# A change to a kernel

A Trainium2 kernel in Tile. Each change is traced through the code before it is run; then its result is given, and at the end why.

## The inputs

From the reference program:

~~~python
D_MODEL = 1024
BATCH = 1
SEQ = 256
DEPTH = 2
HEAD_DIM = 64
GROUP_HEADS = 4
GROUP_WIDTH = GROUP_HEADS * HEAD_DIM
N_GROUPS = 4
D_MIX = N_GROUPS * GROUP_WIDTH
NSA_HEADS = GROUP_HEADS
GDN_HEADS = GROUP_HEADS
MLSTM_HEADS = GROUP_HEADS
CMP_STRIDE = 16
CMP_BLOCK = 2 * CMP_STRIDE
CMP_HIDDEN = 256
SLC_BLOCK = 64
N_SLC = 16
N_LOCAL_SLC = 2
WINDOW = 512
Q_BLOCK = 128
FORCE = 1e6
N_BUCKETS = 32
MAX_DISTANCE = 128
SC_WIDTH = 3
GDN_CONV = 4
GDN_CHUNK = 64
MLSTM_CHUNK = 64
D_FF = 2816
N_SUBLAYERS = 3
EPS = 1e-6
D_IN = sum(s for _, s in IN_LAYOUT)
N_META = 16
N_EVEN = (DEPTH + 1) // 2
N_ODD = DEPTH // 2
LRU_WIDTH = D_MODEL // 2
LRU_HEADS = 4
LRU_HEAD_DIM = LRU_WIDTH // LRU_HEADS
CONV_WIDTH = 4
LRU_C = 8.0
MLA_HEADS = 8
MLA_NOPE = 64
MLA_ROPE = 32
MLA_V = 64
MLA_Q_RANK = D_MODEL // 4
MLA_KV_RANK = D_MODEL // 8
ATTN_BLOCK = 128
EVEN_IN = 2 * LRU_WIDTH + MLA_Q_RANK + MLA_KV_RANK + MLA_ROPE
EVEN_MIX = LRU_WIDTH + MLA_HEADS * MLA_V
RET_HEADS = 4
def setup_inputs(seed=0):
    out = dict(first_inputs(seed))
    for name, value in second_inputs(seed + 1).items():
        if name != "x":
            out[name + "_2"] = value
    return out
def setup_inputs(seed=0):
    import zlib
    import numpy as np
    out = dict(_drawn_inputs(seed))
    spreads = {}
    factors = {'norm_g': 3.759,
     'b_in': 3.134,
     'q_norm_g': 8.0,
     'k_norm_g': 8.0,
     'cmp_pos': 2.871,
     'gdn_A_log': 3.621,
     'gdn_norm_g': 8.0,
     'mlstm_norm_g': 8.0,
     'mix_norm_g': 7.314,
     'ev_conv_b_2': 3.943,
     'ev_b_rg_a_2': 47.018,
     'ev_b_rg_x_2': 26.474,
     'ev_q_norm_g_2': 8.0,
     'ev_kv_norm_g_2': 8.0}
    for name, (base, spread) in spreads.items():
        noise = np.random.default_rng([zlib.crc32(name.encode()), seed]).standard_normal(out[name].shape)
        drawn = base * np.exp(spread * noise) if base else spread * noise
        out[name] = jnp.asarray(drawn.astype(out[name].dtype))
    for name, factor in factors.items():
        out[name] = (out[name] * factor).astype(out[name].dtype)
    return out
~~~

## The kernel

This version passes the check below. Parts that the changes do not touch are left out, as marked.

~~~python
import math
from contextlib import ExitStack
import numpy as np
import concourse.bass as bass
import concourse.tile as tile
from concourse import mybir
F32 = mybir.dt.float32
F32R = mybir.dt.float32r
AF = mybir.ActivationFunctionType
ALU = mybir.AluOpType
AX = mybir.AxisListType
PSUM = bass.MemoryType.PSUM
DRAM = bass.MemoryType.DRAM
P = 128
D = 1024
T = 256
KD = 8
FT = 22
EPS = 1e-6
# ... lines 20 to 30 stand in the diff
    b = w[k0 * P:k1 * P][:, cols]
    n = b.shape[1]
    return np.ascontiguousarray(b.reshape(k1 - k0, P, n).transpose(1, 0, 2)).reshape(P, -1)
def colvec(v):
    return np.ascontiguousarray(v.reshape(-1, P).T)
class Plan:
    def __init__(self):
        self.chunks = []
        self.cols = []
        self.rows = []
    def chunk(self, key, a):
        self.chunks.append((key, a))
    def col(self, key, a):
        assert a.shape[0] == P
        self.cols.append((key, a.reshape(P, -1)))
    def row(self, key, a):
        self.rows.append((key, a.reshape(-1)))
class Banks:
    def __init__(self, pool, **names):
        self.pool, self.names = pool, names
        self.at = dict.fromkeys(names, 0)
    def tile(self, shape, dtype, name, bufs=None):
        tags = self.names[name]
        tag = tags[self.at[name] % len(tags)]
        self.at[name] += 1
        return self.pool.tile(shape, dtype, name=name, tag=f"banks_{tag}", bufs=1 if tag in "xy" else 2)
# ... lines 57 to 63 stand in the diff
            self.chunk[k] = (o, n)
            o += P * n
        self.keep = ctx.enter_context(tc.tile_pool(name="keep", bufs=1))
        self.wp = ctx.enter_context(tc.tile_pool(name="wp", bufs=1))
        self.pp = ctx.enter_context(tc.tile_pool(name="pp", bufs=1, space=PSUM))
        self.ones = self.keep.tile([P, P], F32, name="ones")
        nc.vector.memset(self.ones, 1.0)
        self.eps = {}
        for e in (EPS, EPS2):
            c = self.keep.tile([P, 1], F32, name=f"eps{len(self.eps)}")
# ... lines 74 to 86 stand in the diff
            o += c
        self.rows_ap, self.row_at, o = rows_ap, {}, 0
        for k, c in rows:
            self.row_at[k] = (o, c)
            o += c
    def col(self, k, i=None, n=1):
        o, c = self.col_at[k]
        return self.cols[:, o:o + c] if i is None else self.cols[:, o + i:o + i + n]
    def load_rows(self, pool, first, last):
        o = self.row_at[first][0]
        n = sum(self.row_at[last]) - o
        self.row0 = o
        self.rows = pool.tile([P, n], F32, name="rows")
        self.nc.sync.dma_start(self.rows, bass.AP(tensor=self.rows_ap.tensor, offset=self.rows_ap.offset + o,
                                                  ap=[[0, P], [1, n]]))
    def row(self, k):
        o, c = self.row_at[k]
        return self.rows[:, o - self.row0:o - self.row0 + c]
    def raw(self, key, pool, name, bufs):
        o, n = self.chunk[key]
        t = pool.tile([P, n], F32, name=name, bufs=bufs)
        with self.tc.issue_after(self.last(mybir.EngineType.SP)) if self.in_order else ExitStack():
            self.nc.sync.dma_start(t, bass.AP(tensor=self.stream.tensor, offset=self.stream.offset + o,
                                              ap=[[n, P], [1, n]]))
        return t
    def last(self, engine):
        return next(i for i in reversed(self.nc.cur_bb.bb.instructions) if i.engine == engine)
    def split(self, src, hi, lo, pool=False):
        self.nc.scalar.activation(hi, src, AF.Copy)
        (self.nc.gpsimd if pool else self.nc.vector).tensor_tensor(lo, src, hi.bitcast(F32), op=ALU.subtract)
    def weights(self, key, pool=False, raw=None):
        n = self.chunk[key][1]
        if raw is None:
            raw = self.raw(key, self.wp, "wraw", WRAW)
        hi = self.wp.tile([P, n], F32R, name="whi", bufs=4)
        lo = self.wp.tile([P, n], F32R, name="wlo", bufs=4)
        self.split(raw, hi, lo, pool)
        return hi, lo
    def mm(self, ps, w, x, kw, start, stop):
        wh, wl = w
        xh, xl = x
        nc = self.nc
        nc.tensor.matmul(ps, wh[:, kw], xh, start=start, stop=False)
# ... lines 130 to 145 stand in the diff
        self.mod.update(zip(rows, ts))
        for m in range(8):
            for t, (l, j) in zip(ts, rows):
                w = self.raw(f"ada{l}_{j}_{m}", pool, name, bufs)
                if piecewise and j % 3 == 0:
                    nc.gpsimd.tensor_tensor(w, w, self.cond, op=ALU.mult)
                    nc.scalar.activation(w, w, AF.Copy, accum_out=t[:, m:m + 1])
                else:
                    with ExitStack() if piecewise else self.tc.issue_after(self.last(mybir.EngineType.DVE)):
                        nc.vector.scalar_tensor_tensor(w, w, 1.0, self.cond, op0=ALU.mult, op1=ALU.mult,
                                                       accum_out=t[:, m:m + 1])
                if piecewise or m == 7:
                    n = slice(m, m + 1) if piecewise else slice(0, 8)
                    o = self.col_at[f"adab{l}"][0] + 8 * j
                    c, b = t[:, n], self.cols[:, o:o + 8][:, n]
                    s, kind = divmod(j, 3)
                    if kind == 1:
                        g = self.col(f"g{l}_{s}")
                        if m == 0 or not piecewise:
                            bg = pool.tile([P, 8], F32, name="bg", bufs=2)
                            nc.vector.scalar_tensor_tensor(bg, self.cols[:, o:o + 8], 1.0, g, op0=ALU.add, op1=ALU.mult)
                        if piecewise:
                            nc.vector.scalar_tensor_tensor(c, c, g[:, n], bg[:, n], op0=ALU.mult, op1=ALU.add)
                        else:
                            nc.vector.tensor_tensor(c, c, g, op=ALU.mult)
                            nc.vector.tensor_tensor(c, c, bg, op=ALU.add)
                    else:
                        nc.vector.tensor_tensor(c, c, b, op=ALU.add)
# ... lines 174 to 179 stand in the diff
        nc.scalar.activation(s, self.x[m], AF.Square)
        if m == 0:
            self.sqa = s
        elif m < 7:
            nc.gpsimd.tensor_tensor(self.sqa, self.sqa, s, op=ALU.add)
        else:
            self.sq7 = s
    def sum_squares(self, st):
        self.nc.tensor.matmul(st, self.ones, self.sqa, start=True, stop=False)
        self.nc.tensor.matmul(st, self.ones, self.sq7, start=False, stop=True)
        with self.ln_exp():
            self.rstd = self.rstd_of(st, T, 1.0 / D, EPS)
    def scaled(self, m, l, s):
# ... lines 193 to 199 stand in the diff
                                       op0=ALU.mult, op1=ALU.subtract)
    def shift(self, m, l, s):
        hi, lo = self.early
        self.split(self.mod[l, 3 * s][:, m:m + 1].to_broadcast([P, 2]), hi[:, m, T:], lo[:, m, T:])
    def early_products(self, ws, ps, st, at=3):
        n = ps[0].shape[-1]
        for k in range(KD):
            for w, p in zip(ws, ps):
                self.mm(p, w, [a[:, 0:n] for a in self.u[k]], slice(k * P, (k + 1) * P), k == 0, k == KD - 1)
            if k == at:
                self.sum_squares(st)
    def product(self, ps, w, x, width=P):
        for k in range(KD):
            self.mm(ps, w, x[k], slice(k * width, (k + 1) * width), k == 0, k == KD - 1)
        return ps
    def ln_exp(self):
        if self.foreign:
# ... lines 217 to 220 left out
    def rstd_of(self, ps, n, scale, eps, name="rstd"):
        nc = self.nc
        r = self.work.tile([P, n], F32, name=name, bufs=1)
        nc.scalar.activation(r, ps, AF.Ln, bias=self.eps[eps], scale=scale)
        nc.scalar.activation(r, r, AF.Exp, scale=-0.5)
        return r
    def open1(self, ctx):
        self.keep1 = ctx.enter_context(self.tc.tile_pool(name="keep1", bufs=1))
        self.work = ctx.enter_context(self.tc.tile_pool(name="work1", bufs=2))
        self.early = [a[:, :, 0:T + 2] for a in (self.vhi, self.vlo)]
        self.u = [tuple(a[:, k] for a in self.early) for k in range(KD)]
    def constants1(self, cst_ap, where):
        nc = self.nc
        t = self.keep1.tile([P, cst_ap.shape[1]], F32, name="cst")
        nc.sync.dma_start(t, cst_ap)
        self.cst = {k: t[:, o:o + w] for k, (o, w) in where.items()}
    def norm(self):
        nc, hp = self.nc, self.hp
        A, Bc = self.mod[self.l, 4], self.mod[self.l, 3]
        self.h = []
        for k in range(KD):
            t = self.work.tile([P, T], F32, name="nt", bufs=3)
            nc.vector.scalar_tensor_tensor(t, self.x[k], A[:, k:k + 1], self.rstd, op0=ALU.mult, op1=ALU.mult)
            hi = hp.tile([P, T], F32R, name=f"hhi{k}")
            lo = hp.tile([P, T], F32R, name=f"hlo{k}")
            nc.scalar.activation(hi, t, AF.Identity, bias=Bc[:, k:k + 1])
            nc.vector.scalar_tensor_tensor(lo, t, Bc[:, k:k + 1], hi.bitcast(F32), op0=ALU.add, op1=ALU.subtract)
# ... lines 248 to 266 stand in the diff
        if following:
            self.scaled(m, *following)
# ... lines 269 to 287 stand in the diff
            def gated(m, t, b):
                self.foreign = nc.scalar.activation(t[0], t[0], AF.Silu, bias=b[0])
# ... lines 290 to 374 stand in the diff
        nc.gpsimd.memset(tab, NEG)
        nc.sync.dma_start(tab[0:32, :], t5_ap)
        onehot = sb.tile([33, 384], F32, name="onehot")
# ... lines 378 to 384 stand in the diff
        nc = self.nc
        self.bt = self.keep1.tile([P, 4, T], F32, name="bt")
        self.bc = self.keep1.tile([P, 2, 4, 16], F32, name="bc")
        d = dr.tile([P, 4, 384], F32, name="bdram")
        nc.sync.dma_start(d, self.bv)
        nc.sync.dma_start(self.bt, bass.AP(tensor=d.tensor, offset=d.offset + 127, ap=[[1535, P], [384, 4], [1, T]]))
# ... lines 391 to 395 left out
    def mixer(self, l, ada_jobs=()):
        nc, tc = self.nc, self.tc
        psum = Banks(self.pp, pa="b", pc="c", acc="xy", pd="d")
        with tc.tile_pool(name=f"mx{l}", bufs=1) as mx, tc.tile_pool(name=f"mh{l}", bufs=1) as hp:
# ... lines 400 to 403 left out
            for a, n in ((1, "pa"), (0, "acc"), (2, "acc")):
                ps = self.early_ps[a] = [psum.tile([P, T + 2], F32, name=n, bufs=2) for _ in range(2)]
                keys = [f"wc_{l}_{2 * a + f}" for f in range(2)]
                if a == 1:
                    self.early_products([self.weights(k, True) for k in keys], ps, psum.tile([P, T], F32, name="pc"))
# ... lines 409 to 418 left out
    def weave(self, streams):
        live = [[start, pace, g, None] for g, start, pace in streams]
        while live:
            s = min((s for s in live if s[3] is None or s[3] in self.ready), key=lambda s: s[0])
            at = s[0]
# ... lines 424 to 433 left out
    def outputs(self):
# ... lines 435 to 440 left out
        def products(ks, ms):
            for k in ks:
                if k not in ahead:
                    ahead[k] = self.weights(f"wo_{l}_{k}")
            for m in ms:
                for k in ks:
                    self.mm(acc[m // 2][:, m % 2], ahead[k], self.y[k], slice(m * P, (m + 1) * P),
                            k == OUT_ORDER[0] and m % 2 == 0, k == OUT_ORDER[-1] and m % 2 == 1)
        acc = [bank("acc") for _ in range(2)]
# ... lines 450 to 496 left out
        ps = self.proj(f"wa_{l}_3", True)
# ... lines 498 to 508 left out
        ps = [self.psum.tile([P, 384], F32, name="acc", bufs=2) for _ in range(2)]
# ... lines 510 to 545 left out
        ps = [self.psum.tile([P, 512], F32, name="acc", bufs=2) for _ in range(2)]
# ... lines 547 to 581 left out
        ps = self.early_ps[3]
# ... lines 583 to 587 left out
        ps = self.psum.tile([P, 2, 28], F32, name="pc", bufs=2)
# ... lines 589 to 599 left out
        ps = self.psum.tile([P, T], F32, name="acc", bufs=2)
        return self.product(ps, self.weights(key, pool), self.h)
    def proj_tok(self, keys, ps, pool=False):
# ... lines 603 to 662 left out
        ps = big([P, 2, 2, 8])
# ... lines 664 to 687 left out
        ps = big([P, 2, T])
# ... lines 689 to 713 left out
        bg = self.t([P, 2, 4], "cbg")
# ... lines 715 to 726 left out
        nc.vector.tensor_tensor(kbg, psk, self.heads_b(bg), op=ALU.mult)
# ... lines 728 to 732 left out
        wide = [self.c2([P, 2, 4, 64], f"cwide{a}") for a in range(2)]
# ... lines 734 to 753 left out
        ps = big([P, 2, 4, 64])
# ... lines 755 to 860 left out
        ps = big([P, 2, 2, 64])
# ... lines 862 to 881 left out
        ps = big(bb)
# ... lines 883 to 894 left out
        ps = big([P, 2, 4, 4])
# ... lines 896 to 931 left out
        ps = big(bb)
# ... lines 933 to 935 left out
        nc.vector.tensor_tensor(wt, ps, r4, op=ALU.add)
        nc.scalar.activation(wt, wt, AF.Exp)
        ps = big(bb)
# ... lines 939 to 945 left out
        nc.vector.tensor_tensor(sT, ps, wt, op=ALU.mult)
        yield
        ps = big(bb)
# ... lines 949 to 1001 left out
    def compress(self):
# ... lines 1003 to 1017 left out
        for b in range(2):
# ... lines 1019 to 1036 left out
            if b == 0:
# ... lines 1038 to 1041 left out
                ks = self.t([P, 16], "akcs")
# ... lines 1043 to 1060 left out
    def nsa(self):
# ... lines 1062 to 1084 left out
        keys = {(0, 0): kn[0:64], (0, 1): kx[64:128], (1, 0): kx[0:64], (1, 1): kn[64:128]}
# ... lines 1086 to 1107 left out
        for t in range(2):
# ... lines 1109 to 1118 left out
            for b in range(2):
                pt = None
                for hh in range(4):
# ... lines 1122 to 1128 left out
                    nc.scalar.activation(p[:, 0:n], p[:, 0:n], AF.Exp, bias=nmx[:, b, t, hh:hh + 1], scale=-1.0,
                                         accum_out=sm[:, 1 + b, t, hh:hh + 1])
# ... lines 1131 to 1156 left out
        ps = big([P, 2, T])
# ... lines 1158 to 1170 left out
    def weigh(self, w, sums, t, b):
        nc = self.nc
        nc.vector.tensor_scalar(w, sums, 1e-30, None, op0=ALU.max)
        nc.vector.reciprocal(w, w)
        nc.vector.tensor_tensor(w, w, self.sig[:, t, b:12:3], op=ALU.mult)
    def short_conv(self):
        nc, l = self.nc, self.l
        big = self.bank("acc")
# ... lines 1179 to 1181 left out
        ps = big([P, T])
        for f in range(2):
            nc.tensor.matmul(ps, self.ones, sq[:, f], start=f == 0, stop=f == 1)
        r = self.d2([P, T], "br")
        nc.scalar.activation(r, ps, AF.Ln, bias=self.eps[EPS], scale=1.0 / 256)
        nc.scalar.activation(r, r, AF.Exp, scale=-0.5)
# ... lines 1188 to 1194 stand in the diff
OUT_ORDER = (2, 3, 6, 7, 0, 1, 4, 5)
IN_LAYOUT = (
    ("a_q", 256), ("a_k_cmp", 64), ("a_v_cmp", 64), ("a_k_slc", 64), ("a_v_slc", 64), ("a_k_win", 64), ("a_v_win", 64),
    ("a_gate", 12), ("b_b", 256), ("b_c", 256), ("b_x", 256), ("c_q", 256), ("c_k", 256), ("c_v", 256),
# ... lines 1199 to 1201 left out
def in_cols(*parts):
    at, o = {}, 0
    for n, w in IN_LAYOUT:
        at[n] = (o, w)
        o += w
    out = []
    for p in parts:
        if isinstance(p, str):
            o, w = at[p]
# ... lines 1211 to 1223 left out
def plan_mixer(pl, inp, l):
# ... lines 1225 to 1232 left out
    for k in range(0, KD, 2):
        pl.chunk(f"wta_{l}_{k}", blocks(w, k, k + 2, AV_COLS + in_cols("d_v")))
    for b, kv in enumerate("kv"):
        w1, w2 = inp[f"cmp_{kv}_w1"][l], inp[f"cmp_{kv}_w2"][l]
        for r in range(0, 16, 4):
            pl.chunk(f"w1_{l}_{b}_{r}", blocks(w1, r, r + 4, slice(None)))
        pl.chunk(f"w2c_{l}_{b}", blocks(np.concatenate([w2, w2], 1) if b == 0 else w2, 0, 2, slice(None)))
# ... lines 1240 to 1243 left out
    for k in range(0, KD, 2):
        pl.chunk(f"wtb_{l}_{k}", blocks(w, k, k + 2, in_cols("c_z", "d_o")))
    for f in range(2):
        for z in (1, 2, 0):
            put(f"wb_{l}_{f}_{z}", F_TILES[14 + 3 * f + z])
    for k in OUT_ORDER:
# ... lines 1250 to 1255 stand in the diff
def plan_ffn(pl, inp, l, s):
# ... lines 1257 to 1263 stand in the diff
    for m in range(KD):
# ... lines 1265 to 1270 stand in the diff
            pl.col(f"g{l}_{s}", colvec(inp["norm_g"][l, s]))
        b = inp["b_in"][l]
        pl.col(f"bF{l}", np.stack([b[c] for c in F_TILES], 1))
        pl.col(f"qg{l}", np.tile(inp["q_norm_g"][l], 2)[:, None])
        pl.col(f"kg{l}", np.tile(inp["k_norm_g"][l], 2)[:, None])
        pl.col(f"pos{l}", colvec(inp["cmp_pos"][l].reshape(-1)))
        pl.col(f"gcw{l}", inp["gdn_conv_w"][l].reshape(4, 6, P).transpose(2, 1, 0))
        pl.col(f"scw{l}", inp["sc_conv_w"][l].reshape(3, 2, P).transpose(2, 1, 0))
        pl.col(f"mixg{l}", inp["mix_norm_g"][l].reshape(4, P).T)
        pl.row(f"bsc{l}", b[SC_COLS])
        pl.row(f"bsc2_{l}", np.concatenate([inp["gdn_dt_bias"][l], inp["mlstm_f_bias"][l]]))
# ... lines 1282 to 1293 left out
def constants():
# ... lines 1295 to 1327 left out
    t5 = np.ascontiguousarray(oh[0:33], np.float32)
    return pack(c) + (t5,)
TN = 272
TOK = ((0, 128), (128, 256), (256, 272))
EVEN_ORDER = "g0 k0 q0 q1 g1 K a0 c0 a1 a2 c1 q2 a3 c2 r1 r2 q3 a4 a5 c3 r0 g2 a6 r3 g3 F a7".split()
EVEN_POOL = (7, 8, 9, 10, 11)
BUFS = {"acc": 4, "tr": 2}
ALPHA = 4.0 ** 0.25
MLA_SCALE = 96.0 ** -0.5
EVEN_BANKS = dict(acc="bby", out="bbydd")
class Block2(Block1):
    def open2(self, ctx, cst_ap, where):
        nc, tc = self.nc, self.tc
        keep = ctx.enter_context(tc.tile_pool(name="keep2", bufs=1))
        self.work = ctx.enter_context(tc.tile_pool(name="work2", bufs=2))
        self.v = [(self.vhi[:, k], self.vlo[:, k]) for k in range(KD)]
# ... lines 1344 to 1357 stand in the diff
        nc = self.nc
        n = self.z[m].shape[1]
        z, g = self.z[m], self.ln[0][:, m:m + 1]
        nc.vector.tensor_tensor(z, z, self.provisional, op=ALU.subtract)
        if m == 0 and self.v:
            gb = [c[:, :, None] for c in self.ln]
            for i in range(2):
                self.split(gb[i], self.vhi[:, :, n + i:n + i + 1], self.vlo[:, :, n + i:n + i + 1])
        if self.v:
            hi, lo = self.v[m]
            nc.scalar.activation(hi[:, 0:n], z, AF.Copy, scale=g)
            nc.vector.scalar_tensor_tensor(lo[:, 0:n], z, g, hi[:, 0:n].bitcast(F32), op0=ALU.mult, op1=ALU.subtract)
# ... lines 1370 to 1380 left out
        elif m in (5, 6):
# ... lines 1382 to 1401 left out
    def moments(self, tile):
        nc = self.nc
        n = self.z[0].shape[1]
        ps = [tile([P, n]) for _ in range(2)]
# ... lines 1406 to 1409 left out
        self.mean, self.rstd = (w.tile([P, n], F32, name=k, bufs=1) for k in ("mean2", "rstd"))
        v = w.tile([P, n], F32, name="var", bufs=1)
        nc.scalar.activation(v, ps[1], AF.Square, scale=1.0 / D)
        nc.scalar.activation(self.mean, ps[1], AF.Copy, scale=1.0 / D)
# ... lines 1414 to 1417 left out
    def normed_z(self, hp=None):
        nc = self.nc
        g, b = self.ln
        mean, rstd = self.mean, self.rstd
# ... lines 1422 to 1433 left out
    def ahead(self, psum, key, o, moments=None):
        nc = self.nc
        n = self.z[0].shape[1]
        ps = psum.tile([P, n - o + 2], F32, name="acc", bufs=4)
# ... lines 1438 to 1447 left out
    def dense(self, psum, key, x, n, pool=False, name="acc"):
        ps = psum.tile([P, n], F32, name=name)
# ... lines 1450 to 1455 left out
    def mlp(self, l, n, out_ap=None):
        nc, tc = self.nc, self.tc
        psum = Banks(self.pp, acc="dc", st="b", tr="xy")
        with tc.tile_pool(name=f"qg{l}", bufs=1) as gp:
            g = []
            pair = lambda shape: psum.tile(shape, F32, name="st", bufs=2)
            for m in range(32):
                a, shift = self.ahead(psum, f"m1_{l}_{m}", 0, pair if m == 0 else None)
                if m == 0:
                    steps = self.normed_z()
# ... lines 1466 to 1468 left out
                hi = gp.tile([P, n], F32R, name=f"ghi{m}")
                lo = gp.tile([P, n], F32R, name=f"glo{m}")
# ... lines 1471 to 1485 left out
    def even(self, hp, h):
        nc, tc, c = self.nc, self.tc, self.cst
        psum = Banks(self.pp, o="x", s="c", t="d", **EVEN_BANKS)
        with tc.tile_pool(name="ex", bufs=1) as ex:
            def t(shape, name, bufs=1):
                return ex.tile(shape, F32, name=name, bufs=bufs)
            def acc(shape):
                return psum.tile(shape, F32, name="acc")
# ... lines 1494 to 1498 left out
            for first, n, g in ((0, 2, "qng"), (2, 1, "kvng")):
# ... lines 1500 to 1510 left out
                for j in range(n):
                    nc.vector.scalar_tensor_tensor(v[:, j], v[:, j], self.col(g, j), r, op0=ALU.mult, op1=ALU.mult)
                    hi = ex.tile([P, TN], F32R, name=f"lhi{first + j}")
# ... lines 1514 to 1679 left out
    def odd(self, hk, cst_ap, where):
        nc, tc = self.nc, self.tc
        psum = Banks(self.pp, acc="bbxy", b="dc")
        with tc.tile_pool(name="ox", bufs=1) as ox:
# ... lines 1684 to 1787 left out
    def store(self, pieces, psum, sb, out_ap):
        nc = self.nc
        ps = psum.tile([P, 2, 2], F32, name="st")
        sums = ((self.sq, self.sq7), (self.sd, self.z[7]))
        ones = self.ones[:, 0:1]
# ... lines 1793 to 1815 left out
def plan_even(pl, inp):
# ... lines 1817 to 1827 left out
    def query(q):
        uq = inp["ev_w_uq_2"][0]
        parts = []
# ... lines 1831 to 1887 left out
    return np.arange(TN, dtype=np.float32)[:, None] * inv.astype(np.float32)[None, :]
def pack(c):
    where, o, parts = {}, 0, []
    for k, a in c.items():
        a = np.asarray(a, np.float32).reshape(P, -1)
        where[k] = (o, a.shape[1])
# ... lines 1894 to 1906 left out
def constants3():
# ... lines 1908 to 1910 left out
    for hd in range(4):
        lg = math.log(1.0 - 2.0 ** (-5.0 - hd))
        for i, (t0, t1) in enumerate(TOK):
            q0 = max(0, t0 - 16)
            d = (np.arange(q0, T) + 16)[None, :] - np.arange(t0, t0 + P)[:, None]
            c[f"dec{i}_{hd}"] = np.where(d >= 0, np.exp(lg * np.maximum(d, 0)), 0.0) / 16.0
    return pack(c)
def second(b, cst2, where2, cst3, where3, out_ap):
    nc, tc = b.nc, b.tc
    with ExitStack() as ctx:
        b.open2(ctx, cst2, where2)
        hk = ctx.enter_context(tc.tile_pool(name="hk", bufs=1))
        with tc.tile_pool(name="yk", bufs=1) as yk:
            b.even(yk, b.h)
# ... lines 1925 to 1959 stand in the diff
    plan_cols2(pl, inp)
    for l in range(2):
        for j in range(9):
# ... lines 1963 to 1971 left out
def kernel(**inputs):
    import concourse.bacc as bacc
    from concourse.bass_utils import run_bass_kernel_spmd
    inp = {k: np.asarray(v) for k, v in inputs.items()}
    pl = plan_all(inp)
    cst1, where1, onehot = constants()
# ... lines 1978 to 1980 left out
    stream = np.empty(sum(P * n for _, n in sizes), np.float32)
    o = 0
    for _, a in pl.chunks:
        stream[o:o + a.size] = a.reshape(-1)
        o += a.size
    arrays = {
# ... lines 1987 to 1995 stand in the diff
    }
    nc = bacc.Bacc("TRN2", target_bir_lowering=False, num_devices=1)
    ap = {k: nc.dram_tensor(f"in_{k}_dram", a.shape, F32, kind="ExternalInput").ap() for k, a in arrays.items()}
    out = nc.dram_tensor("out_0_dram", (T, D), F32, kind="ExternalOutput").ap()
# ... lines 2000 to 2006 stand in the diff
~~~

## The check

Each version is built for the chip and then run in the instruction-level simulator with its race detector on. The run must end, and the outputs must be finite and agree with the reference within bounds. A version can fail by a data race, a semaphore race, a deadlock, NaN or inf, wrong values, a read of memory that it has not written, or a refusal by the build. The simulator fills memory that was never written with NaN and refuses most reads of bytes that still belong to an earlier tile. Tile gives a tile its slot at its first write; tiles of one tag take their slots in the order in which the code first writes them, while other ready work may be reordered; a deadlock over slots is found when the kernel is built. The race detector takes semaphore waits and drains, with what follows from them, as order. Queue order serves between TensorE's matmuls and transposes, except in the row-tile case below; on another engine it does not order a compute instruction's write after an earlier compute instruction's read, whatever the distance. It also counts as data races, when nothing orders them, two engines on one PSUM bank and 32-partition quadrant, reads included; two matmuls from different row tiles of one tiling mode into one bank and quadrant; and two Pool instructions in which different Q7 cores both read or both write the same 16 partitions, the cores being counted from each operand's start partition. A wait on an engine's compute instruction covers its earlier compute instructions. Most reads of SBUF or PSUM bytes last written under another tensor's name are refused, padding included.

## Change 1, to the kernel above

~~~diff
--- before.py
+++ after.py
@@ -20,11 +20,10 @@
 EPS2 = 1e-5
 NEG = -1e30
 WRAW = 4
-FIRST = 6
-LO0, LO1 = 8, 20
-CALLS = list(range(FIRST, 3 * FIRST))
-SHIFTS = (1, 3, 4, 6, 8, 8)
+WIDE = 6
+FIRST = 8
 PLACES = 16
+ADA0 = 8
 SIDE = 12
 W2_CUTS = ((0, 8), (8, 15), (15, 22))
 def blocks(w, k0, k1, cols):
@@ -57,7 +56,7 @@
 class Core:
     def __init__(self, nc, tc, ctx, stream, sizes, cols_ap, cols, rows_ap, rows, ident_ap):
         self.nc, self.tc = nc, tc
-        self.in_order = False
+        self.in_order = self.in_parts = False
         self.stream, self.chunk, o = stream, {}, 0
         for k, n in sizes:
             assert k not in self.chunk
@@ -74,13 +73,13 @@
             nc.vector.memset(c, e)
             self.eps[e] = c
         self.ident = self.keep.tile([P, P], F32, name="ident")
-        nc.sync.dma_start(self.ident, ident_ap)
+        self.ident_ap = ident_ap
         self.z = [self.keep.tile([P, TN], F32, name=f"z{m}") for m in range(KD)]
         self.x = [z[:, TN - T:] for z in self.z]
         self.vhi, self.vlo = (self.keep.tile([P, KD, TN + 2], F32R, name=n) for n in ("vhi", "vlo"))
         n = sum(c for _, c in cols)
         self.cols = self.keep.tile([P, n], F32, name="cols")
-        nc.sync.dma_start(self.cols, cols_ap)
+        self.cols_ap = cols_ap
         self.col_at, o = {}, 0
         for k, c in cols:
             self.col_at[k] = (o, c)
@@ -130,16 +129,15 @@
         nc.tensor.matmul(ps, wh[:, kw], xl, start=False, stop=False)
         nc.tensor.matmul(ps, wl[:, kw], xh, start=False, stop=stop)
 class Block1(Core):
-    def condition(self, c_ap, psum, pool):
+    def in_turn(self, tile, ap):
+        with self.tc.issue_after(self.last(mybir.EngineType.SP)):
+            self.nc.sync.dma_start(tile, ap)
+    def condition(self, c_ap):
         nc = self.nc
         self.mod = {}
-        c = pool.tile([1, D], F32, name="crow", tag="g", bufs=PLACES)
-        nc.sync.dma_start(c, c_ap)
         self.cond = self.keep1.tile([P, D], F32, name="cond")
-        for n in (slice(0, 512), slice(512, D)):
-            ps = psum.tile([P, 512], F32, name="acc2", bufs=3)
-            nc.tensor.matmul(ps, self.ones[0:1, :], c[:, n], start=True, stop=True)
-            self.foreign = nc.scalar.activation(self.cond[:, n], ps, AF.Silu)
+        nc.sync.dma_start(self.cond, bass.AP(tensor=c_ap.tensor, offset=c_ap.offset, ap=[[0, P], [1, D]]))
+        self.foreign = nc.scalar.activation(self.cond, self.cond, AF.Silu)
     def ada(self, pool, rows, name="wada", bufs=2, piecewise=False):
         nc = self.nc
         ts = [self.keep1.tile([P, 8], F32, name=f"mod{l}_{j}") for l, j in rows]
@@ -174,6 +172,39 @@
                         if kind == 2 and s != 1:
                             nc.vector.tensor_scalar(c, c, 0.5, None, op0=ALU.mult)
                 yield
+    def ada_parts(self, pool, rows, name="wada", bufs=3):
+        nc = self.nc
+        for l, j in rows:
+            t = self.mod[l, j] = self.keep1.tile([P, 8], F32, name=f"mod{l}_{j}")
+            o = self.col_at[f"adab{l}"][0] + 8 * j
+            s, kind = divmod(j, 3)
+            for m in range(8):
+                w = self.raw(f"ada{l}_{j}_{m}", pool, name, bufs)
+                c, b = t[:, m:m + 1], self.cols[:, o + m:o + m + 1]
+                nc.vector.scalar_tensor_tensor(w, w, 1.0, self.cond, op0=ALU.mult, op1=ALU.mult, accum_out=c)
+                if kind == 1:
+                    g = self.col(f"g{l}_{s}")
+                    if m == 0:
+                        bg = pool.tile([P, 8], F32, name="bg", bufs=2)
+                        nc.vector.scalar_tensor_tensor(bg, self.cols[:, o:o + 8], 1.0, g, op0=ALU.add, op1=ALU.mult)
+                    nc.vector.scalar_tensor_tensor(c, c, g[:, m:m + 1], bg[:, m:m + 1], op0=ALU.mult, op1=ALU.add)
+                elif kind == 2 and s != 1:
+                    nc.vector.tensor_scalar(c, c, b, 0.5, op0=ALU.add, op1=ALU.mult)
+                else:
+                    nc.vector.tensor_tensor(c, c, b, op=ALU.add)
+                yield
+    def strips(self, ps, stat, parts, ks=range(KD)):
+        for k in ks:
+            j = 32 * (k % 4)
+            self.nc.tensor.matmul(ps[j:j + 32], stat[:, k:k + 1].to_broadcast([P, 32]), parts[k], start=k < 4, stop=k >= 4)
+    def columns(self, ps, psum, pool):
+        nc = self.nc
+        a = pool.tile([P, 512], F32, name="strips", bufs=2)
+        nc.scalar.activation(a, ps, AF.Copy)
+        out = psum.tile([P, 4], F32, name="st")
+        for i in range(4):
+            nc.tensor.matmul(out[:, i:i + 1], a[:, i * P:(i + 1) * P], self.col("strip"), start=True, stop=True)
+        return out
     def squares(self, m):
         nc = self.nc
         s = self.work.tile([P, T], F32, name="sqt" if m else "sqa", bufs=2 if m else 1)
@@ -193,7 +224,7 @@
         nc = self.nc
         hi, lo = self.early
         A = self.mod[l, 3 * s + 1]
-        if (l, 3 * s) in self.mod:
+        if (l, 3 * s) in self.mod and not self.in_parts:
             self.shift(m, l, s)
         nc.scalar.activation(hi[:, m, 0:T], self.x[m], AF.Copy, scale=A[:, m:m + 1])
         nc.vector.scalar_tensor_tensor(lo[:, m, 0:T], self.x[m], A[:, m:m + 1], hi[:, m, 0:T].bitcast(F32),
@@ -248,19 +279,6 @@
             self.h.append((hi, lo))
             yield
         self.ready.add("h")
-    def load_x(self, x_ap, psum, pool):
-        nc = self.nc
-        tok = []
-        for t in range(2):
-            a = pool.tile([P, D], F32, name="xtok", bufs=2)
-            nc.sync.dma_start(a, x_ap[t * P:(t + 1) * P, :])
-            tok.append(a)
-        for m in range(KD):
-            ps = psum.tile([P, T], F32, name="acc2", bufs=3)
-            for t in range(2):
-                nc.tensor.transpose(ps[:, t * P:(t + 1) * P], tok[t][:, m * P:(m + 1) * P], self.ident)
-            nc.scalar.activation(self.x[m], ps, AF.Copy)
-            self.squares(m)
     def add_out(self, m, ps, gate, following):
         self.nc.vector.scalar_tensor_tensor(self.x[m], ps, gate[:, m:m + 1], self.x[m],
                                             op0=ALU.mult, op1=ALU.add)
@@ -269,19 +287,19 @@
             self.squares(m)
         else:
             self.split(self.z[m], *self.h[m])
-    def ffn(self, l, s, ada1, ada2, start=None, side=None):
+    def ffn(self, l, s, ada1, ada2, begin=None, side=None):
         nc, tc = self.nc, self.tc
-        psum = Banks(self.pp, acc="bbccdd", st="xy", acc2="ddy")
+        psum = Banks(self.pp, acc="bbccdd", st="xy", acc2="ddy", late="dd")
         with tc.tile_pool(name=f"fh{l}_{s}", bufs=1) as hp:
             keys = lambda m: [f"w13_{l}_{s}_{m}_{z}" for z in range(2)]
             acc = lambda n=T + 2: [psum.tile([P, n], F32, name="acc") for _ in range(2)]
             st = lambda: psum.tile([P, T], F32, name="st")
             g, places = [None] * FT, [None] * (FT // 2)
-            m0 = 0
+            m0, late, steps = 0, [], None
             def scaled(ps):
                 t = []
                 for z in range(2):
-                    a = hp.tile([P, T], F32, name="se", bufs=2 * FIRST + 4 if start else 4)
+                    a = hp.tile([P, T], F32, name="se", bufs=4)
                     nc.vector.tensor_tensor(a, ps[z][:, 0:T], self.rstd, op=ALU.mult)
                     t.append(a)
                 return t
@@ -290,85 +308,69 @@
                 d = hp.tile([P, T], F32, name="sb", bufs=2)
                 nc.vector.scalar_tensor_tensor(d, t[1], b[1], t[0], op0=ALU.add, op1=ALU.mult)
                 if places[m // 2] is None:
-                    places[m // 2] = hp.tile([P, 4, T], F32R, name="g", bufs=PLACES if start else FT // 2)
+                    places[m // 2] = hp.tile([P, 4, T], F32R, name="g", bufs=PLACES if begin else FT // 2)
                 g[m] = [places[m // 2][:, 2 * (m % 2) + i] for i in range(2)]
                 self.split(d, *g[m], True)
-            if start:
+            if begin:
                 m0 = FIRST
                 self.in_order = True
-                raws, shifts = start(psum, hp)
-                held = []
-                n = 0
-                for m in range(m0):
-                    ps = acc(T)
-                    ws = [self.weights(k, m == 0, r) for k, r in zip(keys(m), raws)]
-                    if m == 0:
-                        self.early_products(ws, ps, st())
-                    else:
-                        for z in range(2):
-                            self.product(ps[z], ws[z], [(a[:, 0:T], b[:, 0:T]) for a, b in self.u])
-                    held.append((raws, scaled(ps)))
-                    if m + 1 < m0:
-                        raws = [self.raw(k, hp, "g", PLACES) for k in keys(m + 1)]
-                    for k in range(n, SHIFTS[m]):
-                        next(shifts)
-                        self.shift(k, l, s)
-                    n = SHIFTS[m]
-                self.in_order = False
-                loaded = self.last(mybir.EngineType.SP)
-            steps = self.ada(hp, ada1)
+                late = begin(psum, hp)
+                self.in_parts = True
+                steps = self.ada_parts(hp, ada1 + ada2)
+            else:
+                steps = self.ada(hp, ada1)
             for m in range(m0, FT):
-                with tc.issue_after(loaded) if start and m < m0 + 2 else ExitStack():
-                    ps = acc()
-                    if m == 0:
-                        self.early_products([self.weights(k, True) for k in keys(0)], ps, st())
-                    else:
-                        for z in range(2):
-                            self.product(ps[z], self.weights(keys(m)[z], z == 1 and (m % 2 == 1 or start and LO0 <= m < LO1)), self.u)
+                ps = acc()
+                if m == 0:
+                    self.early_products([self.weights(k, True) for k in keys(0)], ps, st())
+                else:
+                    for z in range(2):
+                        self.product(ps[z], self.weights(keys(m)[z], z == 1 and m % 2 == 1), self.u)
                 b = hp.tile([P, 2], F32, name="sh", bufs=4)
                 t = scaled(ps)
                 for z in range(2):
-                    nc.vector.tensor_copy(b[:, z:z + 1], ps[z][:, T:T + 1])
+                    if begin:
+                        nc.scalar.activation(b[:, z:z + 1], ps[z][:, T:T + 1], AF.Copy)
+                    else:
+                        nc.vector.tensor_copy(b[:, z:z + 1], ps[z][:, T:T + 1])
                 gated(m, t, [b[:, z:z + 1] for z in range(2)])
-                if start and m in CALLS:
-                    i, z = divmod(CALLS.index(m), 2)
-                    raws, t = held[i]
-                    c = psum.tile([P, P], F32, name="st")
-                    nc.tensor.transpose(c, self.shifted(raws[z], self.mod[l, 3 * s], hp), self.ident)
-                    if z == 0:
-                        late = hp.tile([P, 2], F32, name="late", bufs=2)
-                    nc.scalar.activation(c, c, AF.Copy, accum_out=late[:, z:z + 1])
-                    if z == 1:
-                        gated(i, t, [late[:, z:z + 1] for z in range(2)])
+                if late:
+                    gated(*late.pop(0))
                 if m == SIDE and side:
                     with tc.issue_after(self.last(mybir.EngineType.SP)):
                         side(psum, hp)
-                a = 8 * len(ada1)
-                with tc.issue_after(loaded) if start and m < m0 + 3 else ExitStack():
+                if begin:
+                    if m >= ADA0:
+                        next(steps)
+                else:
+                    a = 8 * len(ada1)
                     for _ in range((m + 1 - m0) * a // (FT - m0) - (m - m0) * a // (FT - m0)):
                         next(steps)
-            for _ in steps:
-                pass
-            steps = self.ada(hp, ada2)
+            self.in_order = False
+            if not begin:
+                for _ in steps:
+                    pass
+                steps = self.ada(hp, ada2)
             self.h = [(a[:, 0:TN], b[:, 0:TN]) for a, b in zip(*([v[:, k] for k in range(KD)] for v in (self.vhi, self.vlo)))]
             for m in range(KD):
                 ps = psum.tile([P, T], F32, name="acc2", bufs=3)
-                for _ in ada2:
-                    next(steps)
+                if begin:
+                    for _ in range(min(2, 8 * len(ada1 + ada2) - (FT - ADA0) - 2 * m)):
+                        next(steps)
+                else:
+                    for _ in ada2:
+                        next(steps)
                 for k0, k1 in W2_CUTS:
                     w = self.weights(f"w2_{l}_{s}_{m}_{k0}")
                     for k in range(k0, k1):
                         self.mm(ps, w, g[k], slice((k - k0) * P, (k - k0 + 1) * P), k == 0, k == FT - 1)
                 self.add_out(m, ps, self.mod[l, 3 * s + 2], (l, 1) if s == 0 else (1, 0) if l == 0 else None)
+                if begin and m == 5:
+                    hi, lo = self.early
+                    self.split(self.mod[l, 3][:, :, None].to_broadcast([P, KD, 2]), hi[:, :, T:], lo[:, :, T:])
             for _ in steps:
                 pass
-    def shifted(self, w, shift, pool):
-        nc = self.nc
-        e = pool.tile([P, P], F32, name="shifted", bufs=2)
-        nc.vector.tensor_scalar(e, w[:, 0:P], shift[:, 0:1], None, op0=ALU.mult)
-        for k in range(1, KD):
-            nc.vector.scalar_tensor_tensor(e, w[:, k * P:(k + 1) * P], shift[:, k:k + 1], e, op0=ALU.mult, op1=ALU.add)
-        return e
+            self.in_parts = False
     def bias_tables(self, t5_ap, onehot_ap, psum, sb):
         nc = self.nc
         tab = sb.tile([33, 4], F32, name="tab")
@@ -378,7 +380,7 @@
         nc.sync.dma_start(onehot, onehot_ap)
         v = self.bv = sb.tile([P, 4, 384], F32, name="bv")
         for h in range(4):
-            ps = psum.tile([P, 384], F32, name="acc2", bufs=3)
+            ps = psum.tile([P, 384], F32, name="st")
             nc.tensor.matmul(ps, tab[:, h:h + 1].to_broadcast([33, P]), onehot, start=True, stop=True)
             nc.scalar.activation(v[:, h, :], ps, AF.Copy)
     def skew(self, dr):
@@ -1188,7 +1190,7 @@
         for f in range(2):
             nc.vector.scalar_tensor_tensor(yb[:, f], yb[:, f], self.col(f"mixg{l}", 2 + f), r, op0=ALU.mult, op1=ALU.mult)
             self.split(yb[:, f], *self.y_tile(2 + f))
-PACE = [{"gdn": (3.1, 0.64), "mlstm": (30.0, 1.5), "nsa": (30.0, 0.71), "norm": (0.5, 0.2), "ada": (30.0, 1.5),
+PACE = [{"gdn": (3.1, 0.64), "mlstm": (30.0, 1.5), "nsa": (30.0, 0.71), "norm": (0.5, 0.2), "ada": (8.0, 1.7),
          "out": (0.0, 2.0), "conv": (0.0, 1.0)},
         {"gdn": (4.0, 0.7), "mlstm": (28.6, 1.23), "nsa": (30.0, 0.53), "norm": (0.5, 0.3), "ada": (30.0, 1.5),
          "out": (5.0, 0.5), "conv": (0.0, 1.0)}]
@@ -1250,6 +1252,11 @@
         pl.chunk(f"wo_{l}_{k}", blocks(inp["w_out"][l], k, k + 1, slice(None)))
 def plan_ada(pl, inp, l, j):
     w = inp["ada_w"][l]
+    if l == j == 0:
+        for h in range(2):
+            for q in range(0, KD, 2):
+                pl.chunk(f"ada0_0_{h}_{q}", blocks(w, q, q + 2, slice(512 * h, 512 * (h + 1))))
+        return
     for m in range(8):
         o = j * D + m * P
         pl.chunk(f"ada{l}_{j}_{m}", np.ascontiguousarray(w[:, o:o + P].T))
@@ -1257,7 +1264,14 @@
     w13 = inp["ffn1_w13" if s == 0 else "ffn2_w13"][l]
     w2 = inp["ffn1_w2" if s == 0 else "ffn2_w2"][l]
     F = FT * P
-    for m in range(FT):
+    m0 = 0
+    if l == s == 0:
+        m0 = WIDE
+        o = [z * F + m * P for m in range(WIDE) for z in range(2)]
+        a = np.concatenate([blocks(w13, k, k + 1, slice(i, i + P)) for k in range(KD) for i in o], 1)
+        for i in range(len(o)):
+            pl.chunk(f"w13_wide_{i}", a[:, i * D:(i + 1) * D])
+    for m in range(m0, FT):
         for z in range(2):
             o = z * F + m * P
             pl.chunk(f"w13_{l}_{s}_{m}_{z}", blocks(w13, 0, KD, slice(o, o + P)))
@@ -1265,6 +1279,8 @@
         for k0, k1 in W2_CUTS:
             pl.chunk(f"w2_{l}_{s}_{m}_{k0}", blocks(w2, k0, k1, slice(m * P, (m + 1) * P)))
 def plan_cols1(pl, inp):
+    pl.col("c", colvec(inp["c"][0]))
+    pl.col("strip", (np.arange(P) % 32 == 0).astype(np.float32)[:, None])
     for l in range(2):
         pl.col(f"adab{l}", colvec(inp["ada_b"][l]))
         for s in range(3):
@@ -1344,14 +1360,6 @@
         t = keep.tile([P, cst_ap.shape[1]], F32, name="cst2")
         nc.sync.dma_start(t, cst_ap)
         self.cst = {k: t[:, o:o + w] for k, (o, w) in where.items()}
-    def load_meta(self, meta_ap, psum, pool):
-        nc = self.nc
-        a = pool.tile([16, D], F32, name="meta", tag="xtok", bufs=2)
-        nc.sync.dma_start(a, meta_ap)
-        for m in range(KD):
-            ps = psum.tile([P, 16], F32, name="acc2", bufs=3)
-            nc.tensor.transpose(ps, a[:, m * P:(m + 1) * P], self.ident[0:16, 0:16])
-            nc.vector.tensor_copy(self.z[m][:, 0:16], ps)
     def h_tiles(self, hp, k, n):
         return (hp.tile([P, n], F32R, name=f"hhi{k}"), hp.tile([P, n], F32R, name=f"hlo{k}"))
     def center(self, m):
@@ -1925,35 +1933,114 @@
         b.mlp(0, TN)
         b.odd(hk, cst3, where3)
         b.mlp(1, T, out_ap)
-def first(b, x_ap, c_ap, meta_ap, t5_ap, onehot_ap, cst_ap, where):
-    tc = b.tc
+def first(b, z_ap, c_ap, t5_ap, onehot_ap, cst_ap, where):
+    nc, tc = b.nc, b.tc
     with ExitStack() as ctx:
         b.open1(ctx)
         dr = ctx.enter_context(tc.tile_pool(name="bd", bufs=1, space=DRAM))
-        def start(psum, pool):
-            b.condition(c_ap, psum, pool)
-            b.load_x(x_ap, psum, pool)
+        def begin(psum, pool):
+            b.condition(c_ap)
+            steps = b.ada_parts(pool, [(0, 1)])
+            acc = [psum.tile([P, 2, T], F32, name="acc") for _ in range(WIDE)]
+            n = 2 * WIDE
+            raws, ws = [], []
+            load_z = lambda k: b.in_turn(b.z[k], z_ap[k])
+            def wide():
+                raws.append(b.raw(f"w13_wide_{len(raws)}", pool, "g", PLACES))
+                ws.append(b.weights(f"w13_wide_{len(raws) - 1}", False, raws[-1]))
+            def products(k, f0, f1):
+                for f in range(f0, f1):
+                    i, j = divmod(k * n + f, 8)
+                    b.mm(acc[f // 2][:, f % 2], ws[i], [a[:, 0:T] for a in b.u[k]], slice(j * P, (j + 1) * P),
+                         k == 0 and f % 2 == 0, k == KD - 1 and f % 2 == 1)
+            def feature(k):
+                next(steps)
+                if k == 0:
+                    b.in_turn(b.cols, b.cols_ap)
+                load_z(k)
+                b.scaled(k, 0, 0)
+                b.squares(k)
+            cond = pool.tile([P, KD], F32, name="condc")
+            shift = b.keep1.tile([P, 8], F32, name="mod0_0")
+            o = b.col_at["adab0"][0]
+            sums = [None, None]
+            def shift_part(h, q):
+                if q == 0:
+                    sums[h] = psum.tile([P, 512], F32, name="st")
+                w = b.raw(f"ada0_0_{h}_{2 * q}", pool, "wada", 3)
+                a = [w[:, k % 2 * 512:(k % 2 + 1) * 512] for k in range(KD)]
+                b.strips(sums[h], cond, a, range(2 * q, 2 * q + 2))
+            def finish(h):
+                c = b.columns(sums[h], psum, pool)
+                n = slice(4 * h, 4 * h + 4)
+                nc.vector.tensor_tensor(shift[:, n], c, b.cols[:, o:o + 8][:, n], op=ALU.add)
+                hi, lo = b.early
+                b.split(shift[:, n, None].to_broadcast([P, 4, 2]), hi[:, n, T:], lo[:, n, T:])
+            feature(0)
+            b.foreign = nc.scalar.activation(cond, b.col("c"), AF.Silu)
+            wide()
+            for k in range(KD):
+                if k + 1 < KD:
+                    feature(k + 1)
+                while 8 * len(ws) < n * (k + 1):
+                    wide()
+                if k == 6:
+                    b.sum_squares(psum.tile([P, T], F32, name="st"))
+                products(k, 0, n)
+                if k >= 4:
+                    shift_part(0, k - 4)
+            held = []
+            for m in range(WIDE):
+                t = pool.tile([P, 2, T], F32, name="se2", bufs=FIRST)
+                nc.vector.tensor_tensor(t, acc[m], b.rstd[:, None, :].to_broadcast([P, 2, T]), op=ALU.mult)
+                held.append(t)
+            finish(0)
+            q = 0
+            for m in range(WIDE, FIRST):
+                t = pool.tile([P, 2, T], F32, name="se2", bufs=FIRST)
+                for z in range(2):
+                    raws.append(b.raw(f"w13_0_0_{m}_{z}", pool, "g", PLACES))
+                    ps = psum.tile([P, T], F32, name="acc")
+                    b.product(ps, b.weights(f"w13_0_0_{m}_{z}", False, raws[-1]), [(a[:, 0:T], c[:, 0:T]) for a, c in b.u])
+                    nc.vector.tensor_tensor(t[:, z], ps, b.rstd, op=ALU.mult)
+                    shift_part(1, q)
+                    q += 1
+                held.append(t)
+            parts = [[raws[(12 * k + 4 * i) // 8][:, (12 * k + 4 * i) % 8 * P:][:, 0:512] for k in range(KD)] for i in range(3)]
+            late = pool.tile([P, 4, 4], F32, name="late")
+            def taken(i, ps):
+                nc.vector.tensor_copy(late[:, i], b.columns(ps, psum, pool))
+            ps = [psum.tile([P, 512], F32, name="late") for _ in range(2)]
+            for i in range(2):
+                b.strips(ps[i], shift, parts[i], range(4))
+            finish(1)
+            for i in range(2):
+                b.strips(ps[i], shift, parts[i], range(4, KD))
+            for i in range(2):
+                taken(i, ps[i])
+            ps = [psum.tile([P, 512], F32, name="late") for _ in range(2)]
+            b.strips(ps[0], shift, parts[2])
+            for i in range(4):
+                a = raws[12 + i]
+                b.strips(ps[1][:, i * P:(i + 1) * P], shift, [a[:, k * P:(k + 1) * P] for k in range(KD)])
+            for i in range(2):
+                taken(2 + i, ps[i])
+            psum.at["acc"] += 2
+            c = lambda m, z: late[:, m // 2, 2 * (m % 2) + z:2 * (m % 2) + z + 1]
+            return [(m, [held[m][:, z] for z in range(2)], [c(m, z) for z in range(2)]) for m in range(FIRST)]
+        def side(psum, pool):
+            nc.sync.dma_start(b.ident, b.ident_ap)
+            b.constants1(cst_ap, where)
             b.bias_tables(t5_ap, onehot_ap, psum, pool)
-            steps = b.ada(pool, [(0, 1)], "g", PLACES, True)
-            raws = []
-            for m in range(KD):
-                next(steps)
-                b.scaled(m, 0, 0)
-                if m in (3, 5):
-                    raws.append(b.raw(f"w13_0_0_0_{len(raws)}", pool, "g", PLACES))
-            return raws, b.ada(pool, [(0, 0)], "g", PLACES, True)
-        def side(psum, pool):
-            b.load_meta(meta_ap, psum, pool)
-            b.constants1(cst_ap, where)
             b.skew(dr)
         for l in range(2):
             a = iter(ADA_JOBS[5 * l:])
-            b.ffn(l, 0, next(a), next(a), *((start, side) if l == 0 else ()))
+            b.ffn(l, 0, next(a), next(a), *((begin, side) if l == 0 else ()))
             b.mixer(l, next(a))
             b.ffn(l, 2, next(a), next(a))
 ROWS = [(l, j) for l in range(2) for j in range(9)]
-ADA = (2, 5, 7, 8, 11, 12, 15, 17, 17, 18, 18)
-ADA_JOBS = [ROWS[a:b] for a, b in zip(ADA, ADA[1:])]
+ADA = (2, 5, 5, 8, 11, 12, 15, 17, 17, 18, 18)
+ADA_JOBS = [[(0, 4), (0, 2), (0, 3)]] + [ROWS[a:b] for a, b in zip(ADA[1:], ADA[2:])]
 def plan_all(inp):
     pl = Plan()
     plan_cols1(pl, inp)
@@ -1987,9 +2074,8 @@
         "stream": stream,
         "cols": np.ascontiguousarray(np.concatenate([a for _, a in pl.cols], 1)),
         "rows": np.concatenate([a for _, a in pl.rows]),
-        "x": np.ascontiguousarray(inp["x"][0]),
+        "z": np.ascontiguousarray(np.concatenate([inp["meta_tokens_2"], inp["x"][0]]).T.reshape(KD, P, TN)),
         "c": np.ascontiguousarray(inp["c"]),
-        "meta": np.ascontiguousarray(inp["meta_tokens_2"]),
         "t5": np.ascontiguousarray(inp["t5_table"]),
         "onehot": onehot, "cst1": cst1, "cst2": cst2, "cst3": cst3,
         "ident": np.eye(P, dtype=np.float32),
@@ -2000,7 +2086,7 @@
     with tile.TileContext(nc, schedule_with_timeline_sim=True) as tc, ExitStack() as ctx:
         b = Block2(nc, tc, ctx, ap["stream"], sizes, ap["cols"], [(k, a.shape[1]) for k, a in pl.cols],
                    ap["rows"], [(k, a.size) for k, a in pl.rows], ap["ident"])
-        first(b, ap["x"], ap["c"], ap["meta"], ap["t5"], ap["onehot"], ap["cst1"], where1)
+        first(b, ap["z"], ap["c"], ap["t5"], ap["onehot"], ap["cst1"], where1)
         second(b, ap["cst2"], where2, ap["cst3"], where3, out)
     r = run_bass_kernel_spmd(nc, [{f"in_{k}_dram": a for k, a in arrays.items()}], core_ids=[0])
     return r.results[0]["out_0_dram"].reshape(1, T, D)
~~~

### Trace

1. The hunks, in order.
- Constants: `FIRST` 6 to 8, new `WIDE = 6` and `ADA0 = 8`; `PLACES` stays 16.
- `Core.__init__`: adds `in_parts`; the DMAs into `self.ident` and `self.cols` go, only `ident_ap` and `cols_ap` are kept.
- `in_turn` added; `condition` becomes a broadcast DMA into `cond` and a Silu in place.
- New `ada_parts` (tag `wada`, 3 slots), `strips` (four 32-column PSUM strips), `columns` (a `st` bank).
- `scaled` skips `shift` under `in_parts`; `load_x`, `load_meta` and `shifted` go.
- `ffn`: `begin` for `start`, new bank name `late="dd"`, a new schedule for `steps`, a split at m == 5.
- `bias_tables` moves from `acc2` to `st`; `PACE["ada"]` changes for layer 0.
- Plans: `ada0_0_h_q`, `w13_wide_i`, columns `c` and `strip`; `ADA` regrouped; `z` replaces `x` and `meta`.
- `first`: `begin` and `side` rewritten.

2. Slots and constants of the first hunk. `raws` holds 12 wide pieces plus 4 for m = 6, 7, that is 16, equal to `PLACES`. The eleven later `g` tiles follow them in tag `g`; each needs a raw slot whose last reader is a `strips` call inside `begin`, written earlier. Each raw is 1024 floats, 4 KiB, as is `[P, 4, T]`. No cycle arises.

3. Second hunk: two loads are removed, so their new writers must be found. `self.ident` is loaded in `side` by `nc.sync.dma_start(b.ident, b.ident_ap)` at m == 12. Inside `begin` and the loop up to there, the printed transposes on `ident` are gone (`load_x`, `shifted`, `load_meta` all removed). That one closes.

4. `self.cols` is loaded at one printed place only: `b.in_turn(b.cols, b.cols_ap)` inside `feature`, when k == 0. Who reads `cols` before that? `ffn` with `begin` runs first of all in `first`; `begin` calls `b.condition(c_ap)`, which does not touch `cols`, then `steps = b.ada_parts(pool, [(0, 1)])`, a generator whose body has not started. The `acc`, `cond` and `shift` tiles follow, and `o = b.col_at["adab0"][0]` is only a Python number. Then `feature(0)`.

5. `feature(0)` by hand. Its first line is `next(steps)`; the test `if k == 0:` and the load come after it. The generator runs to its first `yield` with l = 0, j = 1, so `s, kind = divmod(1, 3)` gives s = 0, kind = 1. With m = 0:
- `w = self.raw("ada0_1_0", ...)`, then the `scalar_tensor_tensor` with `accum_out=c`, which reads `w` and `self.cond`, both written.
- `if kind == 1:` is taken: `g = self.col("g0_0")`, a slice of `self.cols`.
- `if m == 0:` is taken: `nc.vector.scalar_tensor_tensor(bg, self.cols[:, o:o + 8], 1.0, g, ...)` reads two slices of `self.cols`.
- `nc.vector.scalar_tensor_tensor(c, c, g[:, m:m + 1], bg[:, m:m + 1], ...)` reads `g` again as a pointer scalar.
- Only then `yield`.
So two Vector instructions that read `cols` are written before the DMA that fills it.

6. Could something put the DMA first all the same? Dependencies are taken from the order in which the code writes the accesses: the read before the write makes a write-after-read edge, which holds the DMA back behind the Vector reads. `in_turn` adds only an `issue_after` the last SP instruction, which is the DMA of `w`; that says nothing of DVE. Nor is there another writer: `self.cols` is a `keep` tile with one slot, first written by that DMA. The omitted lines do not stand on the path from `Core.__init__` to `feature(0)`, except `open1`, which is printed, and the diff's removal of the load in `__init__`. Thus the read meets a tile that no instruction has written yet. If its bytes are read, they are NaN fill or refused; `bg`, every `A` column and all of layer 0 hang on them.

7. Was this safe for the earlier version? There `nc.sync.dma_start(self.cols, cols_ap)` stood in `Core.__init__`, ahead of every reader, so the `ada` generator could read `cols` in its first step. The order inside `feature` is new.

8. The remaining places. Wide indices: `a` has 96 blocks of 128 columns, chunk i takes 8; block k*12 + f gives `divmod(k * n + f, 8)`. k = 0 uses pieces 0 and 1, k = 2 uses 3 and 4, k = 7 uses 10 and 11; `while 8 * len(ws) < n * (k + 1)` makes 2, 5 and 12 of them. With 4 `whi` slots, `ws[4]` needs `ws[0]`, read last at k = 0. Correct.

9. Flags of the wide accumulation: `start` falls on f even at k = 0 and clears the full 2 KiB bank's bits; f odd finds clear bits and overwrites, as the Trainium skill's PSUM page allows for disjoint columns. `acc` tiles take b, b, c, c, d, d, full banks.

10. `strips`: k = 0..3 each start in their own 32-partition quadrant, k = 4..7 accumulate there. For `ps[1]` four 128-column groups share a bank; each finishes in a quadrant before the next start there, which clears bits and not data. The contraction covers 128 rows, so there is only one row tile. `columns` multiplies by `strip`, one at partitions 0, 32, 64, 96, which sums the four strips.

11. `st` banks: `sums[0]` takes x at k = 4, the square sum y at k = 6, `finish(0)`'s output x after `sums[0]` is copied out; `sums[1]` y, `finish(1)` x. Each earlier tile is read before its successor's first write. `late` uses the d slots after `acc[4]` and `acc[5]` are scaled.

12. Steps in `ffn`: 14 in the loop over m = 8..21, then 2 each at m = 0..4, total 24 = 3 * 8. At m = 0 mod (0, 4) and (0, 2) are complete (16 steps); (0, 3) is complete after m = 4, and the split at m == 5 follows. `ADA_JOBS[1]` is empty and mixer 0 takes rows 5..7; whether its `ada` stream ends before `outputs` needs (0, 5) rests on `weave` lines left out.

13. Weighing. Only step 5 stands as a fault, and it holds on every schedule, since program order itself puts the read ahead of the sole write. It is met at the very first Vector work after the condition. The builder might name it as a slot cycle, because a tile gets its slot at its first write and that write must follow the read; the natural description remains a read of memory never written. The forecast is a failure by a read of unwritten `cols`.

Verdict before the run: it reads memory that it has not written, or goes out of bounds (chance of passing: 4 in 100).

### Result

The version read memory that it had not written, or went out of bounds.

~~~text
RuntimeError: Attempt to read data for sbuf tensor cols_81 (id: 20) accessed memory that's uninitialized
~~~

## Trying a fix

Step 5 found this fault. Tensor `cols_81` (id 20) in the message is `self.cols`: the first `next(steps)` in `feature(0)` reads it for `bg` ahead of its only load. The load must come first, and swapping these lines in `feature` supplies that order.

~~~diff
--- before.py
+++ after.py
@@ -1955,7 +1955,7 @@
                          k == 0 and f % 2 == 0, k == KD - 1 and f % 2 == 1)
             def feature(k):
-                next(steps)
                 if k == 0:
                     b.in_turn(b.cols, b.cols_ap)
+                next(steps)
                 load_z(k)
                 b.scaled(k, 0, 0)
~~~

The `cols` DMA now precedes both reads in `ada_parts`, so they depend on its completion. `in_turn` still finds an SP instruction, the `cond` load, and no tile or slot is added. The failing version was already built, so space held. The remaining risk is a second fault that the stop at `cols` hid, for example in the strips, the regrouped rows of mixer 0 or the left-out `weave` lines; the printed counts show none. Chance of passing: 84 in 100.

The patched version passed the check.

The run confirms that the swap of two statements in `feature` is enough for the check; the patched version was not run on a chip. It cures the fault: the reads follow the load they need. It gives up only the place of the first `ada0_1_0` load, which is now issued behind `cols` on SP. The printed lines show no other place to mend, since `ident` is loaded in `side` before its readers.

## Why change 1 failed

The rule that decides the case is that a Vector instruction's read of a tile needs a write of that tile written earlier in the code. It comes from the check as stated and from the message; the order comes from the code. Before the change the load in `Core.__init__` stood ahead of every reader. A chip would be harmed too: `bg` would take whatever SBUF held, and the modulation columns built from it would be wrong (not run).

The trace in hindsight. Step 5 decided it, by running the generator to its first `yield`; step 6 ruled out any other writer.

Step 13 is false in "met at the very first Vector work after the condition": the first Vector instruction there is the `accum_out=c` product, which reads only `w` and `self.cond`; `bg` is the second. Step 1 also misnames the strips as "32-column PSUM strips": `ps[j:j + 32]` takes 32 partitions of PSUM, as step 10 has it. Step 3 miscounts the hunk: the two loads go in the diff's third hunk, while its second only adds `in_parts`.

The recounts hold: 16 raws, pieces 3 and 4 at k = 2, 14 + 10 = 24 steps.

The result settles step 13's doubt about a slot cycle: the build went through and the read was refused. Step 12 left the layer 0 `ada` stream to `weave` lines not printed; the patched version contains it unchanged and passes.

To carry over. When a load moves out of a constructor into a step that also advances a generator, run the generator to its first `yield` and check that every tile it reads already has a writer earlier in the code.
